# A change to a kernel

A Trainium2 kernel in raw Bass. Each change is traced through the code before it is run; then its result is given, and at the end why.

## The inputs

From the reference program:

~~~python
D_MODEL = 1024
BATCH = 1
SEQ = 256
DEPTH = 2
N_A_LAYERS = DEPTH // 2
N_B_LAYERS = DEPTH - N_A_LAYERS
RET_HEADS = 4
RET_QK_DIM = D_MODEL // RET_HEADS
RET_V_DIM = 2 * RET_QK_DIM
RET_CHUNK = 128
RET_ROT_BASE = 10000.0
ATT_HEADS = 8
ATT_HEAD_DIM = D_MODEL // ATT_HEADS
ROPE_DIM = ATT_HEAD_DIM // 4
ROPE_THETA = 500000.0
MOBA_BLOCK = 256
MOBA_TOPK = 3
MOBA_Q_CHUNK = 32
N_GROUPS = 4
EXPERTS_PER_GROUP = 4
D_EXPERT = D_MODEL // 2
EXPERT_TOPK = 2
NORM_EPS = 1e-6
DEPTH_2 = 4
N_MIXERS = 3
MEM_LEN = 256
EPS = 1e-6
DA_HEADS = 8
DA_QK_DIM = 64
DA_V_DIM = 2 * DA_QK_DIM
Q_BLOCK = 128
REL_BUCKETS = 32
REL_MAX_DIST = 128
HG_EXPAND = 128
HG_HEADS = D_MODEL // HG_EXPAND
HG_V_DIM = D_MODEL // HG_HEADS
HG_CHUNK = 64
SG_CHUNK = 128
SG_GROUPS = 8
SG_WIDTH = D_MODEL
SG_GROUP_DIM = SG_WIDTH // SG_GROUPS
CA_HEADS = 4
CA_HEAD_DIM = D_MODEL // CA_HEADS
D_FF = int(math.ceil(8 * D_MODEL / 3 / 256)) * 256
N_A = (DEPTH_2 + 2) // 3
N_B = (DEPTH_2 + 1) // 3
def setup_inputs(seed=0):
    out = dict(first_inputs(seed))
    for name, value in second_inputs(seed + 1).items():
        if name != "x":
            out[name + "_2"] = value
    return out
def setup_inputs(seed=0):
    import zlib
    import numpy as np
    out = dict(_drawn_inputs(seed))
    spreads = {}
    factors = {'attn_norm': 3.715,
     'router_expert_b': 7.304,
     'norm_cross_2': 8.0,
     'norm_mem_2': 8.0,
     'norm_final_2': 2.796,
     'da_lk1_2': 3.289,
     'da_lk2_2': 5.79,
     'da_subln_2': 3.051,
     'hg_lower_bounds_2': 4.706,
     'hg_onorm_2': 5.927,
     'sg_vnorm_2': 8.0}
    for name, (base, spread) in spreads.items():
        noise = np.random.default_rng([zlib.crc32(name.encode()), seed]).standard_normal(out[name].shape)
        drawn = base * np.exp(spread * noise) if base else spread * noise
        out[name] = __import__('jax').numpy.asarray(drawn.astype(out[name].dtype))
    for name, factor in factors.items():
        out[name] = (out[name] * factor).astype(out[name].dtype)
    return out
~~~

## The kernel

This version passes the check below. Parts that the changes do not touch are left out, as marked.

~~~python
from contextlib import ExitStack
import math
import concourse.bass as bass
import numpy as np
from concourse import mybir
F32 = mybir.dt.float32
F32R = mybir.dt.float32r
U32 = mybir.dt.uint32
ALU = mybir.AluOpType
ACT = mybir.ActivationFunctionType
AX = mybir.AxisListType
P = 128
S = 256
T = S // P
D = 1024
KC = D // P
EPS = 1e-6
WIDE = 512
PIECE = 1024
WP = KC * WIDE // PIECE
KP = KC // WP
FU = 256
DP = FU // P
D_FF = int(math.ceil(8 * D / 3 / 256)) * 256
FFN_UNITS = D_FF // FU
GROUPS, EXPERTS, D_EXPERT = 4, 4, D // 2
MOE_UNITS = GROUPS * EXPERTS * D_EXPERT // FU
PER_EXPERT = D_EXPERT // FU
ROUTER = GROUPS + GROUPS * EXPERTS
# ... lines 30 to 37 left out
SLOTS = P // 2
ALL = GROUPS * EXPERTS
# ... lines 40 to 49 stand in the diff
    first, each = {"cross": (4, (4, 4, 4, 0)), "diff": (4, (2, 2, 2, 2, 2, 2, 0, 0)),
                   "moba": (2, (1, 1, 1, 1, 1, 1, 0, 0))}[s.which]
    ends = [first + sum(each[:j + 1]) for j in range(len(each))]
# ... lines 53 to 62 left out
        self.wide, self.out, self.down, self.turn, self.norm, self.h, self.soft, self.heads, self.mixed = (
            count[k] for k in COUNTED)
        self.chunk, self.src, self.blocks, self.width, self.col = chunk, src, blocks, width, col
        self.halves, self.units, self.moe, self.last = halves, units, moe, last
        self.func, self.fused, self.hook, self.early = func, fused, hook, early
        self.n_heads, self.comps, self.chunks, self.dv = n_heads, comps, chunks, dv
        self.causal, self.scale, self.which, self.layer = causal, scale, which, layer
# ... lines 70 to 73 left out
    def add(kind, turns="", what=(), **counted):
        stages.append(Stage(kind, c, **dict(what)))
        for k, v in counted.items():
            c[k] += v
        for m in turns:
            c["turn"] += 1
            TURNS.append(m)
# ... lines 81 to 90 left out
    def gated(units, moe, last=False):
        n = units if moe is None else 0
        add("gated", what=dict(units=units, moe=moe, last=last), wide=n, out=n, down=n, h=1)
    def softmax(heads, comps, chunks, dv, causal, width, which, layer, v_blocks=2, chunk=0):
# ... lines 95 to 174 left out
TURNS = []
PLAN, TOTAL = plan()
# ... lines 177 to 182 stand in the diff
def moes_ahead(n):
    return sum(p.kind == "gated" and p.moe is not None and p.wide <= n for p in PLAN)
# ... lines 185 to 188 left out
def build(nc, dram, out):
    ctx = ExitStack()
    with ctx:
        def sb(name, words, dt=F32):
            return ctx.enter_context(nc.sbuf_tensor(name, [P, words], dt))
        def sem(name):
            return ctx.enter_context(nc.semaphore(name))
# ... lines 196 to 202 left out
        xh = sb("xh", 2 * KC * S, F32R)
        xl = sb("xl", 2 * KC * S, F32R)
        h = sb("h", T * D)
        proj = sb("proj", T * 6144)
        qk = sb("qk", 2 * KC * S)
        y = sb("y", T * D)
        tmp = sb("tmp", T * D)
        table = sb("table", 1536)
        gain = sb("gain", D)
        hidden_h, hidden_l = sb("hidden_h", T * FU, F32R), sb("hidden_l", T * FU, F32R)
        ident = sb("ident", P)
        stat = sb("stat", 192)
        comb = sb("comb", T * ALL)
        lam = sb("lam", 4)
        largest = sb("largest", 1, mybir.dt.int32)
# ... lines 218 to 222 left out
        yv = y[:, :].rearrange("p (t d) -> p t d", t=T)
# ... lines 224 to 226 left out
        bank = [ctx.enter_context(nc.psum_tensor(f"bank{b}", [P, 512], F32)) for b in range(8)]
        skew = nc.dram_tensor("skew", (8 * P * 385,), F32).ap()
        bias_dram = nc.dram_tensor("bias_dram", (8 * 384,), F32).ap()
        def at_of(b):
            at = (b // 2) * 4096 + (b % 2) * 512
# ... lines 232 to 241 left out
        def by_chunk(b):
            return b[:, :].rearrange("p (k m) -> p k m", k=4)
        def hidden_of(s, u):
            if isinstance(u, int) and u == s.units - 1:
                return xh[:, 0:T * FU], xl[:, 0:T * FU]
            return hidden_h[:, :], hidden_l[:, :]
        def moe_wide(u, i):
            if u == 0:
                return stage_w[:, :] if i else proj[:, 0:WP * PIECE]
            return pair_w[i][:, :]
        def moe_down(u, i):
# ... lines 253 to 270 stand in the diff
        landed_d = [sem(f"landed_d{p}") for p in range(DP)]
        split_hw, split_lw = sem("split_hw"), sem("split_lw")
# ... lines 273 to 275 left out
        taken = [sem("taken0"), sem("taken1")]
# ... lines 277 to 285 left out
        logits_done = sem("logits_done")
# ... lines 287 to 302 left out
            sem("hg_prod"), sem("hg_kept"), sem("hg_out"))
        sg_w_in, sg_squared, sg_w_ready, sg_mixed = (
# ... lines 305 to 322 stand in the diff
            return sum(p.kind == "gated" and p.moe is None for p in PLAN[:PLAN.index(s)]) + 1
        block = ctx.enter_context(nc.Block())
        @block.sync
        def _(sp):
            def load_wide(n, first=False, moes=0, behind=None):
                for p in range(WP):
                    if not first:
                        sp.wait_ge(split_lw, 4 * (n - 1) + p + 1)
                    if behind is not None:
                        sp.wait_ge(used_mw[1], WP * (STEPS * behind + STEPS - 2) + p + 1)
# ... lines 333 to 403 left out
        def _(pool):
            step, roots = [0], [0]
            def link(ins):
                step[0] += 1
                ins.then_inc(g_step, 1)
                pool.wait_ge(g_step, step[0])
# ... lines 410 to 432 left out
            def skew_bias():
# ... lines 434 to 436 left out
                rows = bias_dram.rearrange("(h a j) -> h a j", h=8, a=1).broadcast_to([8, P, 384])
# ... lines 438 to 476 left out
        def _(act):
            step = [0]
            def link(ins):
                step[0] += 1
                ins.then_inc(s_step, 1)
                act.wait_ge(s_step, step[0])
# ... lines 483 to 514 left out
            def linear(s):
                out_v = pv(s.width)
                func = {"": ACT.Copy, "silu": ACT.Silu, "sigmoid": ACT.Sigmoid, "gelu": ACT.Gelu}[s.func]
                def one(i):
# ... lines 519 to 563 left out
            def next_wide(s, p):
                act.wait_ge(used_mw[0], WP * (STEPS * s.moe + STEPS - 1) + p + 1)
                high_wide(s.wide, p)
# ... lines 567 to 588 stand in the diff
                    if v:
                        act.wait_ge(way.gated, v)
                    act.activation(qk[:, GATED0:GATED0 + FU], bank[4 + v % 2][:, 0:FU], ACT.Silu).then_inc(way.silu, 1)
                def hidden(v):
                    act.wait_ge(way.turned, v + 1)
                    if v:
# ... lines 595 to 611 stand in the diff
                keep_z(PAIRS - 1)
                for p in range(WP - 2, WP):
                    next_wide(s, p)
            def every(s):
                way = ways[s.moe]
                steps = STEPS * s.moe
                with act.Fori(0, PAIRS) as q:
                    for u in range(HALVES):
                        for i in range(2):
                            n = 2 * u + i
                            act.wait_ge(used_mw[i], WP * (steps + HALVES * q + u + 1))
                            for t in range(T):
                                act.activation(y[:, t * FU:(t + 1) * FU], bank[4 + t][:, 0:FU], ACT.Silu)\
                                    .then_inc(way.silu, 1)
                            act.wait_ge(way.turned, 2 * HALVES * q + n + 1)
                            act.activation(qk[:, 0:T * FU], bank[6][:, :], ACT.Copy).then_inc(way.kept, 1)
                for p in range(WP):
                    next_wide(s, p)
# ... lines 630 to 675 left out
            def attention(s):
# ... lines 677 to 719 left out
                H = s.n_heads
# ... lines 721 to 735 left out
            def keep_half(s, half):
                a = PLAN[PLAN.index(s) - 1]
                for t in range(T):
                    act.wait_ge(turned, 4 * s.turn + 2 * half + t + 1)
                    scale = table[:, GAIN0 + a.layer:GAIN0 + a.layer + 1] if a.which == "diff" else 1.0
# ... lines 741 to 766 left out
            for s in PLAN:
# ... lines 768 to 770 left out
                if s.kind == "turn":
# ... lines 772 to 779 left out
                    if s.turn == 0:
                        act.wait_ge(lam_exp, 1)
                        act.activation(lam[:, 0:4], lam[:, 0:4], ACT.Exp).then_inc(lam_exp, 1)
                elif s.kind == "prenorm" and s.src == "mem":
                    act.wait_ge(lb_exp, 1)
                    act.activation(stat[:, 128:160], stat[:, 128:160], ACT.Exp).then_inc(lb_exp, 1)
# ... lines 786 to 789 left out
                elif s.kind == "gated":
                    if s.moe is not None:
                        for t in range(T):
                            act.wait_ge(logits_turned, 2 * s.moe + t + 1)
# ... lines 794 to 801 stand in the diff
                        with act.Else():
                            every(s)
# ... lines 804 to 811 left out
                elif s.kind == "values":
                    for t in range(T):
                        act.wait_ge(taken[t], s.out)
# ... lines 815 to 822 left out
        def _(dve):
            step, roots = [0], [0]
            vec = nc.vector
            def link(ins):
                step[0] += 1
                ins.then_inc(v_step, 1)
                dve.wait_ge(v_step, step[0])
            def signal(what, at=190):
                vec.memset(stat[:, at:at + 1], 0.0).then_inc(what, 1)
# ... lines 832 to 865 left out
            def scale(s, t):
# ... lines 867 to 908 left out
            def linear(s):
                out_v = pv(s.width)
                def one(i):
# ... lines 912 to 935 left out
            def residual(s):
                nxt = after(s)
                def add(t, half, i):
                    if t == 0:
                        dve.wait_ge(rows0_done, s.wide + i + 1)
                    else:
                        dve.wait_ge(used_w, WP * (s.wide + i + 1))
                    hs = hv[:, t, half * WIDE:(half + 1) * WIDE]
                    vec.tensor_tensor(hs, hs, bank[4 + t][:, :], ALU.add).then_inc(taken[t], 1)
# ... lines 945 to 976 left out
                dve.wait_ge(taken[1], s.out + 2)
# ... lines 978 to 981 left out
                scale(nxt, 1)
                if dense and after(nxt).early:
                    low_wide(s.wide + 1 + i, WP - 1)
            def keep_early(s):
# ... lines 986 to 1094 stand in the diff
                        dve.wait_ge(way.scattered, 4 * q + i + 1)
                        if q:
                            dve.wait_ge(way.added, 4 * (q - 1) + i + 1)
                        hs = hv[:, t, half * WIDE:(half + 1) * WIDE]
                        vec.tensor_tensor(hs, hs, scatter_bank(i)[:, :], ALU.add).then_inc(way.added, 1)
                def gate(v):
                    dve.wait_ge(way.silu, v + 1)
                    if v:
                        dve.wait_ge(way.turned, v)
# ... lines 1104 to 1127 stand in the diff
                next_wide(s, WP - 2)
# ... lines 1129 to 1137 stand in the diff
                            n = 2 * u + i
                            for t in range(T):
                                dve.wait_ge(way.silu, 4 * HALVES * q + 2 * n + t + 1)
                                vec.scalar_tensor_tensor(
                                    out=y[:, 512 + t * FU:512 + (t + 1) * FU], in0=y[:, t * FU:(t + 1) * FU],
                                    scalar=comb[:, bass.ds(2 * q + (t * ALL + i), 1)], in1=bank[4 + t][:, FU:2 * FU],
                                    op0=ALU.mult, op1=ALU.mult).then_inc(way.gated, 1)
                            dve.wait_ge(used_md[i], DP * (steps + HALVES * q + u + 1))
                            for t in range(T):
                                for half in range(2):
                                    hs = hv[:, t, half * WIDE:(half + 1) * WIDE]
                                    vec.tensor_tensor(hs, hs, bank[2 * t + half][:, :], ALU.add).then_inc(way.added, 1)
                for p in range(WP):
                    next_wide(s, p)
                dve.wait_ge(way.added, 4 * MOE_UNITS)
            def gated(s):
# ... lines 1154 to 1165 stand in the diff
                def gate(u, t):
                    dve.wait_ge(silu_done, 2 * (s.down + u) + t + 1)
                    up, sl = bank[4 + t][:, FU:2 * FU], y[:, t * FU:(t + 1) * FU]
                    o = y[:, 512 + t * FU:512 + (t + 1) * FU]
                    vec.tensor_tensor(o, sl, up, ALU.mult).then_inc(taken[t], 1)
# ... lines 1171 to 1262 left out
            def attention(s):
# ... lines 1264 to 1271 left out
                H, C = s.n_heads, s.comps
                def masked(i):
# ... lines 1274 to 1277 left out
                    lg, b = proj[:, SOFT0 + (i % 2) * 512:], bank[4 + i % 2]
                    m = proj[:, BIAS0 + j * S:BIAS0 + (j + 1) * S] if s.which == "diff" else table[:, CAUSAL0:CAUSAL0 + S]
                    for t in range(T):
                        best = stat[:, 16 + 2 * i + t:17 + 2 * i + t]
# ... lines 1282 to 1288 left out
                def combine(j):
# ... lines 1290 to 1295 left out
                    for t in range(T):
                        n = P * (t + 1)
                        e0, e1 = (tmp[:, ((j % 2) * 2 + c) * 512 + t * S:][:, 0:n] for c in range(2))
# ... lines 1299 to 1547 left out
        def _(pe):
# ... lines 1549 to 1678 left out
            def router(s):
# ... lines 1680 to 1690 left out
                for t in range(T):
                    pe.wait_ge(logits_kept, 2 * s.moe + t + 1)
                    mm = pe.transpose(bank[7][:, t * ROUTER:(t + 1) * ROUTER], tmp[0:ROUTER, 1024 + t * P:1024 + (t + 1) * P],
                                      ident[0:ROUTER, 0:ROUTER])
                mm.then_inc(used_router, 1)
                pe.wait_ge(grouped, s.moe + 1)
# ... lines 1697 to 1737 stand in the diff
                        for k in range(KP):
# ... lines 1739 to 1745 stand in the diff
                def turn_hidden(v):
# ... lines 1747 to 1752 stand in the diff
                    mm.then_inc(way.turned, 1)
                def down(v):
# ... lines 1755 to 1762 stand in the diff
                            for i in range(2):
                                half = slice(i * SLOTS, (i + 1) * SLOTS)
                                mm = pe.matmul(bank[side][half, :], qk[:, HIDDEN0 + p * P:][:, half],
                                               moe_down(u, i)[:, p * PIECE + side * WIDE:][:, 0:WIDE],
# ... lines 1767 to 1801 stand in the diff
                def unit(q, u, i):
                    n = 2 * u + i
                    for t in range(T):
                        x = slice(t * P, (t + 1) * P)
                        for p in range(WP):
                            pe.wait_ge(landed_mw[u][p], 32 * (q + (PAIRS * s.moe + 1)))
# ... lines 1808 to 2107 left out
    both = np.concatenate([gate.reshape(D, n, FU), up.reshape(D, n, FU)], axis=2)
# ... lines 2109 to 2113 left out
    wide, down = [], []
# ... lines 2115 to 2136 left out
    half = dim // 2
# ... lines 2138 to 2184 left out
    wide, down = _streams(a)
# ... lines 2186 to 2208 left out
~~~

## The check

Each version is built for the chip and then run in the instruction-level simulator with its race detector on. The run must end, and the outputs must be finite and agree with the reference within bounds. A version can fail by a data race, a semaphore race, a deadlock, NaN or inf, wrong values, a read of memory that it has not written, or a refusal by the build. The simulator fills memory that was never written with NaN and refuses most reads of bytes that still belong to an earlier tile.

## Change 1, to the kernel above

~~~diff
--- before.py
+++ after.py
@@ -40,10 +40,10 @@
 PAIRS = ALL // 2
 HALVES = MOE_UNITS // PAIRS // 2
 STEPS = HALVES * PAIRS
-PICK0, SLOT0, PICKW0, GATED0, HIDDEN0 = 0, 2048, 2816, 3328, 3840
-SEL0, RANK0 = 192, 224
+GATED0, HIDDEN0 = 2048, 2560
+SEL0, RANK0, SLOTW0 = 192, 224, 256
 HEADS0 = 144
-Z0, X0 = 6144, 7168
+X0 = 6144
 COUNTED = ("wide", "out", "down", "turn", "norm", "h", "soft", "heads", "mixed")
 PIECES = T * WP
 def v_pieces(s):
@@ -177,6 +177,14 @@
 def kept(m):
     n = sum(4 if k == "s" else 2 for k in TURNS[:m])
     return n
+def gather_at(v):
+    return {0: 1, 1: 2, 2: 3, 4: 4, 6: 5, 8: 6, 10: 7}.get(v)
+def turn_at(v):
+    return 0 if v == 1 else v // HALVES if v and v % HALVES == 0 else None
+def scatter_at(v):
+    return (v - 3) // HALVES if v % HALVES and v >= 3 else None
+def issued(at, v):
+    return sum(at(w) is not None for w in range(v))
 def moe_of(s):
     m = PLAN[PLAN.index(s) + 3]
     return m.moe if m.kind == "gated" else None
@@ -253,18 +261,31 @@
             if u == 0:
                 return stage_d[:, :] if i else proj[:, WP * PIECE:(WP + DP) * PIECE]
             return pair_d[i][:, :]
-        def moe_x(q):
-            return tmp[:, KC * P:2 * KC * P] if q % 2 else proj[:, X0:X0 + KC * P]
-        def picks(q, t):
-            return qk[:, PICK0 + t * ALL * SLOTS + q * P:][:, 0:P]
-        def weighted(q, t):
-            return qk[:, PICKW0 + (q % 2) * S + t * P:][:, 0:P]
+        def moe_x(r):
+            return qk[:, 0:KC * S] if r % 2 == 0 else proj[:, X0:X0 + KC * S]
+        def gathered_part(e, b):
+            if e < 2:
+                return moe_x(0).rearrange("p (k m) -> p k m", k=KC)[:, 4 * b:4 * b + 4, e * P:(e + 1) * P]
+            at = (4 * (e % 2) + 2 * b) * S
+            return moe_x(e // 2)[:, at:at + 2 * S]
+        def gathered_bank(e, b):
+            return by_chunk(bank[2 + b]) if e < 2 else bank[2 + b][:, :]
+        def picks(t, at, n):
+            return xh[:, t * ALL * SLOTS + at:][:, 0:n]
+        def y_high(t):
+            return xh[:, KC * S + t * D:KC * S + (t + 1) * D]
+        def y_low(t):
+            return xl[:, KC * S + t * D:KC * S + (t + 1) * D]
         def slots(q):
-            return qk[:, SLOT0 + (q % 3) * S:SLOT0 + (q % 3 + 1) * S]
+            return (hidden_l if q % 2 else hidden_h)[:, 0:S]
         def scatter_bank(i):
             return bank[(2, 3, 7, 2)[i]]
-        def z_half(half):
-            return proj[:, Z0 + half * WIDE:Z0 + (half + 1) * WIDE]
+        def z_high(half):
+            return xl[:, half * WIDE:(half + 1) * WIDE]
+        def z_low(half):
+            return xl[:, D + half * WIDE:D + (half + 1) * WIDE]
+        def slot_weight(q):
+            return tmp[:, SLOTW0 + q:SLOTW0 + q + 1]
         def columns(s, i):
             return slice(s.col, s.col + WIDE) if s.blocks == 1 else bass.ds(s.col + i * WIDE, WIDE)
         landed_w = [sem(f"landed_w{p}") for p in range(WP)]
@@ -305,18 +326,22 @@
             sem("sg_w_in"), sem("sg_squared"), sem("sg_w_ready"), sem("sg_mixed"))
         stored, out_stored = sem("stored"), sem("out_stored")
         table_free = sem("table_free")
-        grouped, ranked, counted = sem("grouped"), sem("ranked"), sem("counted")
+        grouped, totaled, ranked, counted = sem("grouped"), sem("totaled"), sem("ranked"), sem("counted")
         landed_mw = [[sem(f"landed_mw{u}{p}") for p in range(WP)] for u in range(HALVES)]
         landed_md = [[sem(f"landed_md{u}{p}") for p in range(DP)] for u in range(HALVES)]
         used_mw = [sem(f"used_mw{i}") for i in range(2)]
         used_md = [sem(f"used_md{i}") for i in range(2)]
         class Way:
             def __init__(self, n):
-                self.picked, self.gathered, self.slots_kept = sem(f"picked{n}"), sem(f"gathered{n}"), sem(f"slots_kept{n}")
+                self.picked, self.gathered = sem(f"picked{n}"), sem(f"gathered{n}")
+                self.y_high, self.y_split = sem(f"y_high{n}"), sem(f"y_split{n}")
+                self.slots_turned, self.slots_kept = sem(f"slots_turned{n}"), sem(f"slots_kept{n}")
+                self.weights, self.weighed, self.weights_kept = (
+                    sem(f"weights{n}"), sem(f"weighed{n}"), sem(f"weights_kept{n}"))
                 self.x_left, self.x_right = sem(f"x_left{n}"), sem(f"x_right{n}")
                 self.silu, self.gated, self.turned, self.kept = (
                     sem(f"moe_silu{n}"), sem(f"moe_gated{n}"), sem(f"moe_turned{n}"), sem(f"moe_kept{n}"))
-                self.z_left, self.z_right = sem(f"z_left{n}"), sem(f"z_right{n}")
+                self.z_high, self.z_low = sem(f"z_high{n}"), sem(f"z_low{n}")
                 self.scattered, self.added = sem(f"scattered{n}"), sem(f"added{n}")
         ways = [Way(n) for n in range(2)]
         def down0(s):
@@ -567,22 +592,27 @@
             def sparse(s):
                 way = ways[s.moe]
                 steps = STEPS * s.moe
-                def keep_gathered(q):
-                    act.wait_ge(way.gathered, 3 * q + 1)
+                def keep_gathered(e):
+                    act.wait_ge(way.gathered, 2 * e + 1)
+                    if e >= 4:
+                        for i in range(2):
+                            act.wait_ge(used_mw[i], WP * (steps + 4 * (e // 2 - 1)))
+                    act.activation(gathered_part(e, 0), gathered_bank(e, 0), ACT.Copy).then_inc(way.x_left, 1)
+                def keep_slots(q):
+                    act.wait_ge(way.slots_turned, q + 1)
                     if q >= 2:
-                        for i in range(2):
-                            act.wait_ge(used_mw[i], WP * (steps + HALVES * (q - 1)))
-                    act.activation(moe_x(q)[:, 0:WIDE], bank[2][:, :], ACT.Copy).then_inc(way.x_left, 1)
-                    act.wait_ge(way.gathered, 3 * q + 3)
-                    if q >= 3:
-                        act.wait_ge(way.scattered, 4 * (q - 2))
+                        act.wait_ge(way.scattered, 4 * (q - 1))
                     act.activation(slots(q), bank[7][:, 0:S], ACT.Copy).then_inc(way.slots_kept, 1)
                 def keep_z(q):
                     for i in range(2):
                         act.wait_ge(used_md[i], DP * (steps + HALVES * (q + 1)))
                     if q:
                         act.wait_ge(way.scattered, 4 * q)
-                    act.activation(z_half(0), bank[0][:, :], ACT.Copy).then_inc(way.z_left, 1)
+                    else:
+                        act.wait_ge(way.weights_kept, 1)
+                    for half in range(2):
+                        act.activation(z_high(half), bank[half][:, :], ACT.Copy, scale=slot_weight(q))\
+                            .then_inc(way.z_high, 1)
                 def silu(v):
                     for i in range(2):
                         act.wait_ge(used_mw[i], WP * (steps + v + 1))
@@ -595,17 +625,19 @@
                         for i in range(2):
                             act.wait_ge(used_md[i], DP * (steps + v))
                     act.activation(qk[:, HIDDEN0:HIDDEN0 + FU], bank[6][:, 0:FU], ACT.Copy).then_inc(way.kept, 1)
+                for t in range(T):
+                    act.activation(y_high(t), yv[:, t, :], ACT.Copy).then_inc(way.y_high, 1)
                 keep_gathered(0)
                 for v in range(STEPS):
-                    q = v // HALVES
                     if v:
                         hidden(v - 1)
                     silu(v)
-                    if v % HALVES == 0:
-                        if q:
-                            keep_z(q - 1)
-                        if q + 1 < PAIRS:
-                            keep_gathered(q + 1)
+                    if v and v % HALVES == 0:
+                        keep_z(v // HALVES - 1)
+                    if gather_at(v) is not None:
+                        keep_gathered(gather_at(v))
+                    if turn_at(v) is not None:
+                        keep_slots(turn_at(v))
                 hidden(STEPS - 1)
                 for p in range(WP - 2):
                     next_wide(s, p)
@@ -794,8 +826,7 @@
                             act.activation(tmp[0:ROUTER, 1024 + t * P:1024 + (t + 1) * P], bank[6 - t][0:ROUTER, t * P:(t + 1) * P],
                                            ACT.Copy).then_inc(logits_kept, 1)
                         act.wait_ge(logits_done, 2 * s.moe + 1)
-                        act.activation(stat[:, 0:8], stat[:, 0:8], ACT.Exp)
-                        act.activation(stat[:, 8:10], stat[:, 8:10], ACT.Exp).then_inc(logits_done, 1)
+                        act.activation(stat[:, 0:16], stat[:, 0:16], ACT.Exp).then_inc(logits_done, 1)
                         act.wait_ge(counted, s.moe + 1)
                         with act.If(act.value_load(largest[0:1, 0:1], min_val=0, max_val=S) < SLOTS + 1):
                             sparse(s)
@@ -986,109 +1017,127 @@
                 if after(s).early:
                     keep_split(after(s).turn, after(s).chunk, range(2))
             def route(s):
+                ROWS = 1 + GROUPS
                 lg = stat[:, 16:16 + T * ROUTER].rearrange("p (t n) -> p t n", t=T)
+                all_rows = stat[:, 16:16 + T * ROUTER].rearrange("p (r c) -> p r c", r=T * ROWS)
                 pg = stat[:, 0:8].rearrange("p (t g) -> p t g", t=T)
-                dv2 = stat[:, 8:10].rearrange("p (t g) -> p t g", t=T)
-                rank = stat[:, 168:176].rearrange("p (t g) -> p t g", t=T)
-                def rows(a, g):
-                    return tmp[:, a:a + T * g].rearrange("p (t g) -> p t g", t=T)
-                sel, weights = rows(SEL0, ALL), comb[:, :].rearrange("p (t n) -> p t n", t=T)
-                m, km, gate, v1, v2, w1, w2 = (rows(2 * i, 1) for i in range(7))
-                key, one_g, el, e1, e2, wi, rest = (rows(16 + 8 * i, 4) for i in range(7))
-                prod = rows(128, 16)
-                def wide(a, g):
-                    return a.broadcast_to([P, T, g])
+                dv = stat[:, 8:16].rearrange("p (t g) -> p t g", t=T)
+                rank = stat[:, 168:172].rearrange("p (r c) -> p r c", r=1).broadcast_to([P, T * ROWS, 4])
+                def rows(a):
+                    return tmp[:, a:a + T * ROUTER].rearrange("p (r c) -> p r c", r=T * ROWS)
+                def tops(a):
+                    return tmp[:, a:a + T * ROWS].rearrange("p (r c) -> p r c", c=1)
+                key, one1, one2 = (rows(T * ROUTER * n) for n in range(3))
+                rest, both = rows(T * ROUTER * 3), rows(T * ROUTER * 3)
+                top1, top2, km = (tops(160 + T * ROWS * n) for n in range(3))
+                def wide(a):
+                    return a.broadcast_to([P, T * ROWS, 4])
                 def best(values, top, one):
                     link(vec.tensor_reduce(top, values, AX.X, ALU.max))
-                    link(vec.tensor_tensor(key, values, wide(top, 4), ALU.is_equal))
+                    link(vec.tensor_tensor(key, values, wide(top), ALU.is_equal))
                     link(vec.tensor_tensor(key, key, rank, ALU.mult))
                     link(vec.tensor_reduce(km, key, AX.X, ALU.max))
-                    link(vec.tensor_tensor(one, key, wide(km, 4), ALU.is_equal))
-                for t in range(T):
-                    for g in range(4):
-                        ins = vec.memset(stat[:, 168 + 4 * t + g:169 + 4 * t + g], float(4 - g))
+                    link(vec.tensor_tensor(one, key, wide(km), ALU.is_equal))
+                def by_group(a, t):
+                    return a.rearrange("p (t r) c -> p t r c", t=T)[:, t, 1:ROWS, :]
+                def group_of(t):
+                    return one1[:, t * ROWS, :]
+                for c in range(4):
+                    ins = vec.memset(stat[:, 168 + c:169 + c], float(4 - c))
                 link(ins)
                 dve.wait_ge(late_in, 64)
                 dve.wait_ge(used_router, s.moe + 1)
                 bias = stat[:, 128 + ROUTER * s.moe:128 + ROUTER * (s.moe + 1)].rearrange("p (t n) -> p t n", t=1)
                 link(vec.tensor_tensor(lg, bank[7][:, 0:T * ROUTER].rearrange("p (t n) -> p t n", t=T),
                                        bias.broadcast_to([P, T, ROUTER]), ALU.add))
-                def spread(out, e):
+                best(all_rows, top1, one1)
+                link(vec.scalar_tensor_tensor(out=rest, in0=one1, scalar=-3e38, in1=all_rows, op0=ALU.mult, op1=ALU.add))
+                best(rest, top2, one2)
+                link(vec.tensor_tensor(both, one1, one2, ALU.add))
+                def chosen(out, a):
                     for t in range(T):
                         ins = vec.tensor_tensor(
-                            out[:, t, :].rearrange("p (g e) -> p g e", g=GROUPS),
-                            one_g[:, t, :].rearrange("p (g e) -> p g e", e=1).broadcast_to([P, GROUPS, EXPERTS]),
-                            e[:, t:t + 1, :].broadcast_to([P, GROUPS, EXPERTS]), ALU.mult)
+                            out[:, t * ALL:(t + 1) * ALL].rearrange("p (g e) -> p g e", g=GROUPS),
+                            group_of(t).rearrange("p (g e) -> p g e", e=1).broadcast_to([P, GROUPS, EXPERTS]),
+                            by_group(a, t), ALU.mult)
                     return ins
-                best(lg[:, :, 0:4], m, one_g)
-                link(vec.tensor_tensor(pg, lg[:, :, 0:4], wide(m, 4), ALU.subtract))
-                ev = lg[:, :, 4:ROUTER].rearrange("p t (g e) -> p t e g", g=GROUPS)
-                pr = prod.rearrange("p t (e g) -> p t e g", e=EXPERTS)
-                for t in range(T):
-                    ins = vec.tensor_tensor(pr[:, t], ev[:, t], one_g[:, t:t + 1, :].broadcast_to([P, EXPERTS, GROUPS]),
-                                            ALU.mult)
-                link(ins)
-                link(vec.tensor_reduce(el, pr, AX.X, ALU.add))
-                best(el, v1, e1)
-                link(vec.tensor_scalar(rest, e1, 3e38, None, ALU.mult))
-                link(vec.tensor_tensor(rest, el, rest, ALU.subtract))
-                best(rest, v2, e2)
-                link(vec.tensor_tensor(dv2, v2, v1, ALU.subtract))
-                signal(logits_done)
-                link(vec.tensor_tensor(wi, e1, e2, ALU.add))
-                spread(sel, wi).then_inc(grouped, 1)
+                chosen(tmp[:, SEL0:SEL0 + T * ALL], both).then_inc(grouped, 1)
+                def per_row(a):
+                    return a.rearrange("p (t r) c -> p t (r c)", t=T)
+                m1, m2 = per_row(top1), per_row(top2)
+                vec.tensor_tensor(pg, lg[:, :, 0:4], m1[:, :, 0:1].broadcast_to([P, T, 4]), ALU.subtract)
+                vec.tensor_tensor(dv, m2[:, :, 1:ROWS], m1[:, :, 1:ROWS], ALU.subtract).then_inc(logits_done, 1)
+                dve.wait_ge(totaled, s.moe + 1)
+                link(vec.tensor_reduce(tmp[:, 280:281], bank[5][:, 0:ALL], AX.X, ALU.max))
+                vec.tensor_copy(largest[:, :], tmp[:, 280:281]).then_inc(counted, 1)
                 dve.wait_ge(logits_done, 2 * s.moe + 2)
-                link(vec.tensor_reduce(gate, pg, AX.X, ALU.add))
-                link(vec.reciprocal(gate, gate))
-                link(vec.tensor_scalar(w1, dv2, 1.0, None, ALU.add))
-                link(vec.reciprocal(w1, w1))
-                link(vec.tensor_tensor(w1, w1, gate, ALU.mult))
-                link(vec.tensor_tensor(w2, w1, dv2, ALU.mult))
-                vec.tensor_tensor(e1, e1, wide(w1, 4), ALU.mult)
-                link(vec.tensor_tensor(e2, e2, wide(w2, 4), ALU.mult))
-                link(vec.tensor_tensor(wi, e1, e2, ALU.add))
+                gate, w1, w2 = (tmp[:, a:a + 8].rearrange("p (t g) -> p t g", t=T) for a in (288, 296, 304))
+                vec.tensor_scalar(w1, dv, 1.0, None, ALU.add)
+                link(vec.tensor_reduce(gate[:, :, 0:1], pg, AX.X, ALU.add))
+                vec.reciprocal(w1, w1)
+                link(vec.reciprocal(gate[:, :, 0:1], gate[:, :, 0:1]))
                 dve.wait_ge(ranked, s.moe + 1)
-                link(vec.tensor_reduce(tmp[:, 168:169], bank[7][:, 64 + T * ALL:64 + (T + 1) * ALL], AX.X, ALU.max))
-                vec.tensor_copy(largest[:, :], tmp[:, 168:169]).then_inc(counted, 1)
-                vec.tensor_tensor(tmp[:, RANK0:RANK0 + T * ALL], bank[7][:, 64:64 + T * ALL], tmp[:, SEL0:SEL0 + T * ALL],
-                                  ALU.mult)
-                link(spread(weights, wi))
+                link(vec.tensor_tensor(tmp[:, RANK0:RANK0 + T * ALL], bank[7][:, 64:64 + T * ALL], tmp[:, SEL0:SEL0 + T * ALL],
+                                       ALU.mult))
+                def weigh():
+                    done, weights = [0], ways[s.moe].weights
+                    def then(ins):
+                        done[0] += 1
+                        ins.then_inc(weights, 1)
+                        dve.wait_ge(weights, done[0])
+                    then(vec.tensor_tensor(w1, w1, gate[:, :, 0:1].broadcast_to([P, T, 4]), ALU.mult))
+                    then(vec.tensor_tensor(w2, w1, dv, ALU.mult))
+                    for one, w in ((one1, w1), (one2, w2)):
+                        for t in range(T):
+                            o = by_group(one, t)
+                            ins = vec.tensor_tensor(
+                                by_group(key if one is one1 else rest, t), o,
+                                w[:, t, :].rearrange("p (g e) -> p g e", e=1).broadcast_to([P, GROUPS, EXPERTS]), ALU.mult)
+                    then(ins)
+                    for t in range(T):
+                        ins = vec.tensor_tensor(by_group(key, t), by_group(key, t), by_group(rest, t), ALU.add)
+                    then(ins)
+                    then(chosen(comb, key))
+                return weigh
             def next_wide(s, p):
                 dve.wait_ge(used_mw[1], WP * (STEPS * s.moe + STEPS - 1) + p + 1)
                 low_wide(s.wide, p)
-            def sparse(s):
+            def sparse(s, weigh):
                 way = ways[s.moe]
                 steps = STEPS * s.moe
                 iota = table[:, IOTA0 + 1:IOTA0 + 1 + SLOTS].rearrange("p (e n) -> p e n", e=1)
                 def pick(e0, n):
                     for t in range(T):
-                        at = PICK0 + t * ALL * SLOTS + e0 * SLOTS
                         rank = tmp[:, RANK0 + t * ALL + e0:][:, 0:n].rearrange("p (e n) -> p e n", n=1)
-                        ins = vec.tensor_tensor(qk[:, at:at + n * SLOTS].rearrange("p (e n) -> p e n", e=n),
+                        ins = vec.tensor_tensor(picks(t, e0 * SLOTS, n * SLOTS).rearrange("p (e n) -> p e n", e=n),
                                                 iota.broadcast_to([P, n, SLOTS]), rank.broadcast_to([P, n, SLOTS]),
                                                 ALU.is_equal)
                     ins.then_inc(way.picked, 1)
-                def weigh(q):
-                    if q >= 2:
-                        dve.wait_ge(way.gathered, 3 * (q - 1))
-                    for t in range(T):
-                        w = comb[:, t * ALL + 2 * q:][:, 0:2].rearrange("p (e n) -> p e n", n=1)
-                        ins = vec.tensor_tensor(weighted(q, t).rearrange("p (e n) -> p e n", e=2),
-                                                picks(q, t).rearrange("p (e n) -> p e n", e=2),
-                                                w.broadcast_to([P, 2, SLOTS]), ALU.mult)
-                    ins.then_inc(way.picked, 1)
-                def keep_gathered(q):
-                    dve.wait_ge(way.gathered, 3 * q + 2)
-                    if q >= 2:
+                def split_y(t):
+                    dve.wait_ge(way.y_high, t + 1)
+                    vec.tensor_tensor(y_low(t), yv[:, t, :], y_high(t).bitcast(F32), ALU.subtract).then_inc(way.y_split, 1)
+                def keep_weights():
+                    dve.wait_ge(way.weighed, 1)
+                    w = bank[6][:, S:S + ALL].rearrange("p (q e) -> p q e", e=2)
+                    for e in range(2):
+                        half = slice(e * SLOTS, (e + 1) * SLOTS)
+                        ins = vec.tensor_copy(tmp[half, SLOTW0:SLOTW0 + PAIRS].rearrange("p (q e) -> p q e", e=1),
+                                              w[half, :, e:e + 1])
+                    ins.then_inc(way.weights_kept, 1)
+                def keep_gathered(e):
+                    dve.wait_ge(way.gathered, 2 * e + 2)
+                    if e >= 4:
                         for i in range(2):
-                            dve.wait_ge(used_mw[i], WP * (steps + HALVES * (q - 1)))
-                    vec.tensor_copy(moe_x(q)[:, WIDE:2 * WIDE], bank[3][:, :]).then_inc(way.x_right, 1)
+                            dve.wait_ge(used_mw[i], WP * (steps + 4 * (e // 2 - 1)))
+                    vec.tensor_copy(gathered_part(e, 1), gathered_bank(e, 1)).then_inc(way.x_right, 1)
                 def keep_z(q):
-                    for i in range(2):
-                        dve.wait_ge(used_md[i], DP * (steps + HALVES * (q + 1)))
                     if q:
                         dve.wait_ge(way.scattered, 4 * q)
-                    vec.tensor_copy(z_half(1), bank[1][:, :]).then_inc(way.z_right, 1)
+                    for half in range(2):
+                        dve.wait_ge(way.z_high, 2 * q + half + 1)
+                        vec.scalar_tensor_tensor(out=z_low(half), in0=bank[half][:, :], scalar=slot_weight(q),
+                                                 in1=z_high(half).bitcast(F32), op0=ALU.mult, op1=ALU.subtract)\
+                            .then_inc(way.z_low, 1)
                 def add(q):
                     for i in range(2 * T):
                         t, half = i // 2, i % 2
@@ -1104,24 +1153,21 @@
                     vec.tensor_tensor(qk[:, GATED0 + FU:GATED0 + 2 * FU], qk[:, GATED0:GATED0 + FU],
                                       bank[4 + v % 2][:, FU:2 * FU], ALU.mult).then_inc(way.gated, 1)
                 pick(0, 2)
-                dve.wait_ge(way.picked, 1)
-                weigh(0)
                 pick(2, ALL - 2)
                 keep_gathered(0)
-                dve.wait_ge(way.picked, 3)
-                weigh(1)
+                weigh()
+                for t in range(T):
+                    split_y(t)
                 for v in range(STEPS):
-                    q = v // HALVES
                     gate(v)
-                    if v % HALVES == 0:
-                        if q:
-                            keep_z(q - 1)
-                        if q + 1 < PAIRS:
-                            keep_gathered(q + 1)
-                        if q + 2 < PAIRS:
-                            weigh(q + 2)
-                    elif q:
-                        add(q - 1)
+                    if v == 1:
+                        keep_weights()
+                    if v and v % HALVES == 0:
+                        keep_z(v // HALVES - 1)
+                    if gather_at(v) is not None:
+                        keep_gathered(gather_at(v))
+                    if scatter_at(v) is not None:
+                        add(scatter_at(v))
                 for p in range(WP - 2):
                     next_wide(s, p)
                 keep_z(PAIRS - 1)
@@ -1129,9 +1175,10 @@
                 add(PAIRS - 1)
                 next_wide(s, WP - 1)
                 dve.wait_ge(way.added, 4 * PAIRS)
-            def every(s):
+            def every(s, weigh):
                 way = ways[s.moe]
                 steps = STEPS * s.moe
+                weigh()
                 with dve.Fori(0, PAIRS) as q:
                     for u in range(HALVES):
                         for i in range(2):
@@ -1154,12 +1201,12 @@
                 if s.moe is None:
                     dense(s)
                     return
-                route(s)
+                weigh = route(s)
                 dve.wait_ge(counted, s.moe + 1)
                 with dve.If(dve.value_load(largest[0:1, 0:1], min_val=0, max_val=S) < SLOTS + 1):
-                    sparse(s)
+                    sparse(s, weigh)
                 with dve.Else():
-                    every(s)
+                    every(s, weigh)
                 for t in range(T):
                     signal(h_ready[t], 190 + t)
             def dense(s):
@@ -1697,41 +1744,65 @@
                 upto = proj[:, CUM0 + (HG_LEVELS + 1) * P:CUM0 + (HG_LEVELS + 2) * P]
                 ones = table[:, ONE0:ONE0 + 1].broadcast_to([P, P])
                 sel = [tmp[:, SEL0 + t * ALL:SEL0 + (t + 1) * ALL] for t in range(T)]
-                rank = [bank[7][:, 64 + t * ALL:64 + (t + 1) * ALL] for t in range(T + 1)]
-                pe.matmul(rank[2], ones, sel[0], start=True, stop=False)
-                pe.matmul(rank[2], ones, sel[1], start=False, stop=True)
+                rank = [bank[7][:, 64 + t * ALL:64 + (t + 1) * ALL] for t in range(T)]
+                pe.wait_ge(taken[1], s.out)
+                pe.matmul(bank[5][:, 0:ALL], ones, sel[0], start=True, stop=False)
+                pe.matmul(bank[5][:, 0:ALL], ones, sel[1], start=False, stop=True).then_inc(totaled, 1)
                 pe.matmul(rank[0], upto, sel[0], start=True, stop=True)
                 pe.matmul(rank[1], upto, sel[1], start=True, stop=False)
                 pe.matmul(rank[1], ones, sel[0], start=False, stop=True).then_inc(ranked, 1)
             def sparse(s):
                 way = ways[s.moe]
                 steps = STEPS * s.moe
-                def gather(q):
-                    pe.wait_ge(way.picked, 3 if q else 1)
+                def gather(e, v):
+                    pe.wait_ge(way.picked, 2 if e else 1)
+                    if e:
+                        pe.wait_ge(way.x_left, e)
+                        pe.wait_ge(way.x_right, e)
+                    if issued(scatter_at, v):
+                        pe.wait_ge(way.added, 4 * issued(scatter_at, v))
+                    if e >= 2:
+                        pe.wait_ge(way.y_split, T)
+                    for b in range(2):
+                        if e < 2:
+                            for k in range(4 * b, 4 * b + 4):
+                                for t in range(T):
+                                    mm = pe.matmul(bank[2 + b][:, (k % 4) * P:(k % 4 + 1) * P], yv[:, t, k * P:(k + 1) * P],
+                                                   picks(t, e * P, P).bitcast(F32), start=t == 0, stop=t == T - 1)
+                        else:
+                            for j in range(2):
+                                k = 4 * (e % 2) + 2 * b + j
+                                o = bank[2 + b][:, j * S:(j + 1) * S]
+                                for t in range(T):
+                                    chosen = picks(t, e // 2 * S, S)
+                                    pe.matmul(o, y_high(t)[:, k * P:(k + 1) * P], chosen, start=t == 0, stop=False)
+                                    mm = pe.matmul(o, y_low(t)[:, k * P:(k + 1) * P], chosen, start=False, stop=t == T - 1)
+                        mm.then_inc(way.gathered, 1)
+                def turn_slots(q, v):
                     if q:
-                        pe.wait_ge(way.x_left, q)
-                        pe.wait_ge(way.x_right, q)
                         pe.wait_ge(way.slots_kept, q)
-                    if q >= 3:
-                        pe.wait_ge(way.added, 4 * (q - 2))
-                    for k in range(KC):
+                    if issued(scatter_at, v):
+                        pe.wait_ge(way.added, 4 * issued(scatter_at, v))
+                    for t in range(T):
+                        mm = pe.transpose(bank[7][:, t * P:(t + 1) * P], picks(t, q * P, P).bitcast(F32), ident[:, :])
+                    mm.then_inc(way.slots_turned, 1)
+                def weigh_slots():
+                    pe.wait_ge(way.weights, 5)
+                    for q in range(PAIRS):
                         for t in range(T):
-                            mm = pe.matmul(bank[2 + k // 4][:, (k % 4) * P:(k % 4 + 1) * P],
-                                           yv[:, t, k * P:(k + 1) * P], picks(q, t), start=t == 0, stop=t == T - 1)
-                        if k % 4 == 3:
-                            mm.then_inc(way.gathered, 1)
-                    pe.wait_ge(way.picked, q + 3 if q else 2)
-                    for t in range(T):
-                        mm = pe.transpose(bank[7][:, t * P:(t + 1) * P], weighted(q, t), ident[:, :])
-                    mm.then_inc(way.gathered, 1)
+                            mm = pe.matmul(bank[6][:, S + 2 * q:S + 2 * q + 2], picks(t, q * P, P).bitcast(F32),
+                                           comb[:, t * ALL + 2 * q:t * ALL + 2 * q + 2], start=t == 0, stop=t == T - 1)
+                    mm.then_inc(way.weighed, 1)
                 def wide(v):
                     q, u = v // HALVES, v % HALVES
-                    if u == 0:
-                        pe.wait_ge(way.x_left, q + 1)
-                        pe.wait_ge(way.x_right, q + 1)
+                    e = q if q < 2 else q // 2 * 2 + 1
                     if v >= 2:
                         pe.wait_ge(way.gated, v - 1)
                     for p in range(WP):
+                        if p == 0:
+                            pe.wait_ge(way.x_left, e + 1)
+                        if p == (WP // 2 if v == 0 else 0):
+                            pe.wait_ge(way.x_right, e + 1)
                         if v and p == 1:
                             turn_hidden(v - 1)
                         pe.wait_ge(landed_mw[u][p], 32 * (PAIRS * s.moe + q + 1))
@@ -1739,7 +1810,8 @@
                             c = KP * p + k
                             for i in range(2):
                                 half = slice(i * SLOTS, (i + 1) * SLOTS)
-                                mm = pe.matmul(bank[4 + v % 2][half, :], moe_x(q)[:, c * P:(c + 1) * P][:, half],
+                                x = c * S + q % 2 * P + i * SLOTS
+                                mm = pe.matmul(bank[4 + v % 2][half, :], moe_x(q // 2)[:, x:x + SLOTS],
                                                moe_wide(u, i)[:, c * WIDE:(c + 1) * WIDE], start=c == 0, stop=c == KC - 1)
                                 if k == KP - 1:
                                     mm.then_inc(used_mw[i], 1)
@@ -1747,6 +1819,8 @@
                     pe.wait_ge(way.gated, v + 1)
                     if v:
                         pe.wait_ge(way.kept, v)
+                    if v == 1:
+                        pe.wait_ge(way.weights_kept, 1)
                     for c in range(DP):
                         o = GATED0 + FU + c * P
                         mm = pe.transpose(bank[6][:, c * P:(c + 1) * P], qk[:, o:o + P], ident[:, :])
@@ -1755,8 +1829,7 @@
                     q, u = v // HALVES, v % HALVES
                     pe.wait_ge(way.kept, v + 1)
                     if u == 0 and q:
-                        pe.wait_ge(way.z_left, q)
-                        pe.wait_ge(way.z_right, q)
+                        pe.wait_ge(way.z_low, 2 * q)
                     for p in range(DP):
                         pe.wait_ge(landed_md[u][p], 32 * (PAIRS * s.moe + q + 1))
                         for side in range(2):
@@ -1767,35 +1840,39 @@
                                                start=u == 0 and p == 0, stop=u == HALVES - 1 and p == DP - 1)
                                 if side:
                                     mm.then_inc(used_md[i], 1)
-                def scatter(q):
-                    pe.wait_ge(way.z_left, q + 1)
-                    pe.wait_ge(way.z_right, q + 1)
-                    n = min(q + 3, PAIRS)
+                def scatter(q, v):
+                    n = 1 + issued(gather_at, v)
                     pe.wait_ge(way.x_left, n)
                     pe.wait_ge(way.x_right, n)
-                    pe.wait_ge(way.slots_kept, n)
-                    if q == PAIRS - 1:
+                    pe.wait_ge(way.slots_kept, issued(turn_at, v))
+                    if q:
                         pe.wait_ge(way.added, 4 * q)
                     for i in range(2 * T):
                         t, half = i // 2, i % 2
+                        if t == 0:
+                            pe.wait_ge(way.z_low, 2 * q + half + 1)
                         if i == 3:
                             pe.wait_ge(way.added, 4 * q + 1)
-                        pe.matmul(scatter_bank(i)[:, :], slots(q)[:, t * P:(t + 1) * P], z_half(half),
-                                  start=True, stop=True).then_inc(way.scattered, 1)
-                gather(0)
+                        chosen = slots(q)[:, t * P:(t + 1) * P]
+                        pe.matmul(scatter_bank(i)[:, :], chosen, z_high(half), start=True, stop=False)
+                        pe.matmul(scatter_bank(i)[:, :], chosen, z_low(half), start=False, stop=True)\
+                            .then_inc(way.scattered, 1)
+                gather(0, 0)
                 for v in range(STEPS):
-                    q = v // HALVES
                     wide(v)
                     if v:
                         down(v - 1)
-                    if v % HALVES == 0:
-                        if q + 1 < PAIRS:
-                            gather(q + 1)
-                    elif q:
-                        scatter(q - 1)
+                    if v == 1:
+                        weigh_slots()
+                    if gather_at(v) is not None:
+                        gather(gather_at(v), v)
+                    if turn_at(v) is not None:
+                        turn_slots(turn_at(v), v)
+                    if scatter_at(v) is not None:
+                        scatter(scatter_at(v), v)
                 turn_hidden(STEPS - 1)
                 down(STEPS - 1)
-                scatter(PAIRS - 1)
+                scatter(PAIRS - 1, STEPS)
             def every(s):
                 way = ways[s.moe]
                 steps = STEPS * s.moe
~~~

### Trace

1. Hunks in order.
- Constants: GATED0=2048 and HIDDEN0=2560 in `qk`, SLOTW0=256 in `tmp`, X0=6144 in `proj`.
- Schedule helpers `gather_at`, `turn_at`, `scatter_at`, `issued`.
- Views: picks and y_high in `xh`, z and y_low in `xl`, slots in `hidden_h`/`hidden_l`, moe_x in `qk`/`proj`.
- Semaphores: `totaled`, and per Way y_high, y_split, slots_turned, weights, weighed, weights_kept, z_high, z_low.
- ACT sparse: gathered copies, slots, z, and one Exp on `stat[:, 0:16]`.
- DVE: `route` over ten rows at once, deferred `weigh`, new sparse order.
- PE: the total goes to bank 5; new gather, turn_slots, weigh_slots (bank 6) and high/low scatter.

2. Constants: WP=4, KP=2, DP=2, ALL=16, PAIRS=8, MOE_UNITS=32, HALVES=2, STEPS=16.
- `xh` and `xl` have 4096 words. Picks take 0:2048, y_high 2048:4096. z_high is xl 0:1024, z_low 1024:2048, y_low 2048:4096.
- `qk` has 4096 words: moe_x(0) 0:2048, silu 2048:2304, gated 2304:2560, hidden 2560:2816.
- proj 6144:8192 equals the old Z0 plus X0 span, and starts where the streamed weights end.
- Nothing overlaps or overruns.

3. `route`. The 40 logits form 10 rows of 4: row 0 of each t holds the groups, rows 1 to 4 the experts per group.
- tmp use: key 0:40, one1 40:80, one2 80:120, rest/both 120:160, tops 160:190, SEL 192:224, RANK 224:256, slot weights 256:264, total 280, gate/w1/w2 288:312. All disjoint except rest and both.
- `both` is written after `best(rest, top2, one2)` has been linked, and does not read rest. `-3e38*one1 + logits` stays finite.
- `chosen` multiplies the group one-hot by that group's experts, giving index t*16+4g+e, the layout of comb. dv per group becomes exp(v2-v1), w1=gate/(1+dv), w2=w1*dv. The values are right.

4. Does `weigh` overwrite `rest` while `chosen` still reads it? DVE waits `totaled`, which PE raises only after `grouped`, raised by that `chosen`. Ordered. The unlinked w1 is followed by linked instructions on the same strict-FIFO queue before it is reused; each dependent step of `weigh` waits on `weights`, 1 to 5.

5. Bank 5. Router logits used `bank[6 - t]`, so t=1 used bank 5. ACT's copies raise `logits_kept`, which PE awaits before its transposes, and `pe.wait_ge(taken[1], s.out)` covers older DVE reads. `counted` follows the linked reduction of bank 5, and the branch depends on `largest`; wide(1) writes bank 5 long after. `counted` no longer follows `ranked`: the rank reads stay in bank 7, and PE's first write to bank 7 in sparse is turn_slots(0), behind gather(0), which waits `picked`, issued after the linked RANK product. Closed by `picked`.

6. First trips.
- ACT writes y_high(0), y_high(1), then keep_gathered(0) at gathered 1. DVE: pick to 1, pick to 2, keep_gathered(0) at gathered 2, weigh, split_y. PE gather(0) needs picked 1. No cycle.
- v=0: wide(0) waits x_left 1, and x_right 1 only at p=2; chunks 4 to 7, read from p=2 on, come from bank 3. Correct. gather(1) then waits picked 2, x_left 1, x_right 1.
- keep_gathered(1) writes columns 128:256 of each chunk while wide(1) reads 0:128. Disjoint elements; wide uses `c * S + q % 2 * P`.

7. v=1. PE: wide(1) with turn_hidden(0), down(0), weigh_slots, gather(2), turn_slots(0).
- Could weigh_slots hit bank 6 while ACT reads hidden(0)? down(0) waits `kept` 1, so that read is finished.
- DVE keep_weights reads bank 6 after `weighed`; the next PE write there is turn_hidden(1), which waits `weights_kept` 1. Closed.
- Each weigh group finishes t=0,1 before the next start flag; the Trainium skill's PSUM page says a start clears bits of the bank, not data, so earlier columns survive.
- keep_weights takes column 0 for partitions 0:64 and column 1 for 64:128, matching the expert halves. The PSUM input and SBUF output are legal for DVE.

8. v=2 and 3.
- ACT hidden(1), silu(2), keep_z(0): used_md 4 arrives from down(1), PE's work right after wide(2). weights_kept 1 comes from DVE at v=1.
- DVE gate(2), keep_z(0) at z_high 1 and 2. ACT may read bank 1 while DVE reads bank 0, but DVE reads a bank only after ACT's read of it. down(2) waits z_low 2 before rewriting.
- scatter(0) at v=3: x_left and x_right 1+3=4, slots_kept 2, z_low 1 and 2. i=3 reuses bank 2 after added 1. DVE add(0) is at v=3 after gate(3), whose turned 3 comes inside wide(3). No cycle.

9. Middle, v=4. gather(4) and turn_slots(2) wait added 4, given at v=3.
- keep_gathered(4) waits used_mw 16, all four steps of moe_x(0)'s pairs. Entries 6 and 7 wait 32 for moe_x(1).
- wide(4) needs e=3 (gathered at v=2), wide(8) e=5 (v=6), wide(12) e=7 (v=10). All precede.
- keep_slots(2) waits scattered 4, so scatter(0) has read hidden_h. keep_z(1) waits scattered 4 on ACT and DVE before rewriting xl.
- scatter(1) at v=5 waits added 4.

10. Last. scatter(6) is at v=15. ACT hidden(15) and keep_z(7) need scattered 28 and used_md 32, from scatter(6) and down(15). scatter(7,16): x counts 1+7=8, slots_kept 8, added 28. add(7) reaches 32, the awaited 4*PAIRS. Counts balance.

11. Operand types. Gathers 0 and 1 and the transposes bitcast picks to F32 beside F32 partners; gathers 2 to 7 pair F32R with F32R, and scatter pairs F32R slots with F32R z. Outputs are 128, 256 or 512 fp32 columns, within a bank. y_low = y - y_high and z_low = bank*weight - z_high, so high plus low restores precision. Empty slots give zero x, zero weight and zero z.

12. Is `xh`, `xl` or `hidden_*` live across the MoE? The plan's stage list is left out. The mem prenorm's Exp overwrites stat 128:160, where router biases for both MoE stages live, which points to mem being later. PE router reads precede `counted`. y_high reaches PE through y_high, then y_split, then `pe.wait_ge(way.y_split, T)`.

13. `every`: DVE runs `weigh` before the loop and waits weights 5 before comb is read. Thirteen semaphores are added; the total cannot be formed.

14. No failure follows. The riskiest new access is weigh_slots sharing bank 6 with the hidden transposes, closed by `kept` in down(0) and `weights_kept` in turn_hidden(1). What remains uncertain is the unseen liveness of xh/xl and the semaphore total. The forecast is a pass.

Verdict before the run: it passes the check (chance of passing: 83 in 100).

### Result

The version passed the check. It also gave the right result on a Trainium2 chip.

## Why change 1 passed

A near version deadlocked:

~~~text
DeadlockException: Deadlock detected!
simulate(): machine quiescent with 47 timeline(s) still parked — deadlock:
  core 0 I-12257: parked on SemWait { wait: SyncWait { sync_type: semaphore, id: 107, ant_name: Some("split_lw"), wait_mode: sem_ge_imm, wait_value: Some(77), wait_reg: None }, receive_overhead_ns: 29 }
  core 0 I-1227
~~~

From that version to this one:

~~~diff
--- before.py
+++ after.py
@@ -1081,6 +1081,11 @@
                                        ALU.mult))
                 def weigh():
-                    link(vec.tensor_tensor(w1, w1, gate[:, :, 0:1].broadcast_to([P, T, 4]), ALU.mult))
-                    link(vec.tensor_tensor(w2, w1, dv, ALU.mult))
+                    done, weights = [0], ways[s.moe].weights
+                    def then(ins):
+                        done[0] += 1
+                        ins.then_inc(weights, 1)
+                        dve.wait_ge(weights, done[0])
+                    then(vec.tensor_tensor(w1, w1, gate[:, :, 0:1].broadcast_to([P, T, 4]), ALU.mult))
+                    then(vec.tensor_tensor(w2, w1, dv, ALU.mult))
                     for one, w in ((one1, w1), (one2, w2)):
                         for t in range(T):
@@ -1089,9 +1094,9 @@
                                 by_group(key if one is one1 else rest, t), o,
                                 w[:, t, :].rearrange("p (g e) -> p g e", e=1).broadcast_to([P, GROUPS, EXPERTS]), ALU.mult)
-                    link(ins)
+                    then(ins)
                     for t in range(T):
                         ins = vec.tensor_tensor(by_group(key, t), by_group(key, t), by_group(rest, t), ALU.add)
-                    link(ins)
-                    chosen(comb, key).then_inc(ways[s.moe].weights, 1)
+                    then(ins)
+                    then(chosen(comb, key))
                 return weigh
             def next_wide(s, p):
@@ -1175,5 +1180,4 @@
                 steps = STEPS * s.moe
                 weigh()
-                dve.wait_ge(way.weights, 1)
                 with dve.Fori(0, PAIRS) as q:
                     for u in range(HALVES):
@@ -1784,5 +1788,5 @@
                     mm.then_inc(way.slots_turned, 1)
                 def weigh_slots():
-                    pe.wait_ge(way.weights, 1)
+                    pe.wait_ge(way.weights, 5)
                     for q in range(PAIRS):
                         for t in range(T):
~~~

The place that could most easily have broken is `weigh()`, now called inside both branches: `sparse(s, weigh)` under `dve.If`, and `every(s, weigh)` under `dve.Else`. DVE's `link` keeps one Python count, `step[0] += 1`, and waits `dve.wait_ge(v_step, step[0])`. That count advances while the program is being written, for both branches, but a run takes only one.

The near version's `weigh` had four `link` calls. Written twice, they add eight to `step[0]`, while a run raises `v_step` by four. A later `link` on DVE, or one in the second branch if that is taken, then waits for a value four too high, and DVE stops.

The message names `split_lw` at 77, not `v_step`. Likely this is a wait starved because DVE no longer splits weights; the parked DVE instruction is not in the printed excerpt and the body of `low_wide` is left out.

The passing version uses `done, weights = [0], ways[s.moe].weights` inside `weigh`. Each call counts again from zero on a semaphore of that MoE layer, so either branch reaches 5 and `step[0]` is untouched. The rule comes from the code; the message fits it.

The trace in hindsight. The forecast was right, but the main risk was only half closed. Step 4 has "waits on `weights`, 1 to 5" and step 13 has "runs `weigh` before the loop"; neither asked what a shared `step[0]` would do when `weigh` is written in both branches.

Step 10 is false in "hidden(15) and keep_z(7) need scattered 28 and used_md 32": that holds for `keep_z(7)`; `hidden(15)` waits turned 16 and used_md 2*15=30 (first MoE layer).

The other counts stand, among them thirteen added semaphores (6*2+1). Step 12 rested on left-out lines, as it said. The pass settles the semaphore total and, for the path run, the liveness of `xh`, `xl` and `hidden_*`. Whether `every` was run is not shown.

To carry over. When a change moves a helper that waits on a Python-counted semaphore into both arms of a runtime If/Else, compare the count added while writing both arms with the increments of the one arm that runs; a counter restarted per call on its own semaphore keeps them equal here.
